# A change to a kernel

A Trainium2 kernel in Tile. Each change is traced through the code before it is run; then its result is given, and at the end why.

## The inputs

From the reference program:

~~~python
D_MODEL = 1024
BATCH = 1
SEQ = 1024
DEPTH = 1
N_META = 16
EPS = 1e-6
N_BRANCH = 4
POOL_WINDOWS = (2, 4, 8, 16)
POOL_GROUP = 64
POOL_W = POOL_GROUP * 4
MLA_HEADS = 8
QK_NOPE = 64
QK_ROPE = 32
V_DIM = 64
Q_RANK = 256
KV_RANK = 128
ROPE_THETA = 10000.0
MLA_W = MLA_HEADS * V_DIM
Q_BLOCK = 128
CONF_W = 256
CONF_K = 31
SC_W = 256
SC_K = 3
IN_SPLITS = (POOL_W, POOL_W,
             Q_RANK, KV_RANK, QK_ROPE, MLA_W,
             2 * CONF_W, CONF_W,
             3 * SC_W, SC_W,
             N_BRANCH * D_MODEL)
IN_W = sum(IN_SPLITS)
N_MEM = 256
D_MIX = D_MODEL
ML_HEADS = 4
ML_DH = D_MIX // 2 // ML_HEADS
ML_W = ML_HEADS * ML_DH
ML_CHUNK = 64
CONV_W = 4
FX_HEADS = 8
FX_DH = (D_MIX - ML_W) // FX_HEADS
FX_W = FX_HEADS * FX_DH
X_HEADS = 4
X_DH = D_MODEL // X_HEADS
D_FF = 4 * D_MODEL
IN_SIZES = (2 * ML_W, ML_W, ML_W, ML_HEADS, ML_HEADS, FX_W, FX_W, FX_W, FX_HEADS)
IN_COLS = 4 * ML_W + 2 * ML_HEADS + 3 * FX_W + FX_HEADS
def setup_inputs(seed=0):
    out = dict(first_inputs(seed))
    for name, value in second_inputs(seed + 1).items():
        if name != "x":
            out[name + "_2"] = value
    return out
def setup_inputs(seed=0):
    import zlib
    import numpy as np
    out = dict(_drawn_inputs(seed))
    spreads = {}
    factors = {'gate_bias': 8.0,
     'q_norm_g': 8.0,
     'kv_norm_g': 8.0,
     'conf_dw_b': 4.3,
     'conf_ln_g': 2.965,
     'conf_ln_b': 7.571,
     'ml_conv_b_2': 8.0,
     'ml_b_i_2': 64.0,
     'ml_b_f_2': 42.072,
     'fx_b_f_2': 34.928,
     'ln_x_2': 6.886,
     'ln_mem_2': 4.911}
    for name, (base, spread) in spreads.items():
        noise = np.random.default_rng([zlib.crc32(name.encode()), seed]).standard_normal(out[name].shape)
        drawn = base * np.exp(spread * noise) if base else spread * noise
        out[name] = __import__('jax').numpy.asarray(drawn.astype(out[name].dtype))
    for name, factor in factors.items():
        out[name] = (out[name] * factor).astype(out[name].dtype)
    return out
~~~

## The kernel

This version passes the check below. Parts that the changes do not touch are left out, as marked.

~~~python
import math
from contextlib import ExitStack
import numpy as np
import concourse.bass as bass
import concourse.tile as tile
from concourse import mybir
from concourse.masks import make_identity
F32 = mybir.dt.float32
F32R = mybir.dt.float32r
BF16 = mybir.dt.bfloat16
AF = mybir.ActivationFunctionType
ALU = mybir.AluOpType
AX = mybir.AxisListType
PSUM = bass.MemoryType.PSUM
DRAM = bass.MemoryType.DRAM
D = 1024
S = 1024
META = 16
L = S + META
EPS = 1e-6
NEG = -1.0e30
SLOTS = {"B": (1056, 38), "S2": (512, 14), "S1": (256, 10), "st": (16, 24), "P": (512, 8)}
PV, PG, CQ, CKV, KR, MG, CA, CGATE, CG, SB, SC, SX, SG, GL = (
    0, 256, 512, 768, 896, 928, 1440, 1696, 1952, 2208, 2464, 2720, 2976, 3232)
MQ, MK, MV, MO, MI, MF, FQ, FK, FV, FF = 0, 512, 1024, 1536, 2048, 2052, 2056, 2568, 3080, 3592
def pieces(n):
    k = -(-n // 512)
    base = (n // k) // 2 * 2
    out, o = [], 0
    for i in range(k):
        w = base if i < k - 1 else n - o
        out.append((o, w))
        o += w
    assert max(w for _, w in out) <= 512
    return out
def weave(main, fill):
    n = 0
    for i, m in enumerate(main):
        m()
        while n * len(main) < (i + 1) * len(fill):
            fill[n]()
            n += 1
    for f in fill[n:]:
        f()
def interleave(a, b):
    s = [((i + 0.5) / len(x), x[i]) for x in (a, b) for i in range(len(x))]
    return [f for _, f in sorted(s, key=lambda t: t[0])]
# ... lines 48 to 50 left out
    def __init__(self, eng, mem):
        self.eng, self.mem = eng, mem
    def __getattr__(self, f):
        fn = getattr(self.eng, f)
        def call(*args, **kw):
            ins = fn(*args, **kw)
            self.mem.touched(ins, args, kw)
            return ins
        return call
class Mem:
    def __init__(self, tc, sb, pp, last):
        self.tc, self.sb, self.pp = tc, sb, pp
        self.last = last
        self.now = 0
        self.owner = {}
        self.use = []
        self.slot_of = []
        self.log = []
        self.free = {c: list(range(n)) for c, (_, n) in SLOTS.items()}
        self.dies = {}
        self.first = {}
        self.pending = {}
        self.ring = 0
        if last is not None:
            for b, t in enumerate(last):
                self.dies.setdefault(t, []).append(b)
    def new(self, cls, dt, nm):
# ... lines 78 to 96 left out
        t = pool.tile([128, w], dt, tag=f"{cls}{s}", bufs=1, name=f"{nm}_{b}")
        self.owner[t.tensor.name] = b
        return t
    def touched(self, ins, args, kw):
# ... lines 101 to 107 left out
        for b in bufs:
# ... lines 109 to 112 left out
            if b in self.pending:
                self.tc.add_manual_dep(i, self.pending.pop(b), mybir.DependencyInfo(
# ... lines 115 to 122 left out
class X:
    def __init__(self, ker, nk, meta=False):
        self.ker, self.nk, self.t = ker, nk, {}
        self.n = (512 + (META if meta else 0), 512)
        self.off = (META if meta else 0, 0)
    def bufs(self, c, b):
        if (c, b) not in self.t:
            self.t[c, b] = tuple(self.ker.R(2 * self.n[c], nm) for nm in ("xh", "xl"))
        return self.t[c, b]
    def get(self, c, k):
        n = self.n[c]
        return tuple(t[:, (k % 2) * n:(k % 2) * n + n] for t in self.bufs(c, k // 2))
    def main(self, c, k):
        return tuple(t[:, self.off[c]:] for t in self.get(c, k))
    def tok(self, t, k):
        return tuple(v[:, 128 * (t % 4):128 * (t % 4) + 128] for v in self.main(t // 4, k))
class Panel:
    def __init__(self, ker, w, c0, x, evac, fin=None):
        self.ker, self.src, self.x, self.evac, self.fin = ker, (w, c0), x, evac, fin
        self.w, self.left = None, 2
    def step(self, c):
        k = self.ker
        if self.w is None:
            self.w = k.wT(*self.src)
        ps = k.ps()
        k.gemm_T(ps, self.w, self.x, c)
        self.evac(slice(512 * c, 512 * c + 512), ps)
        self.left -= 1
        if not self.left and self.fin is not None:
            self.fin()
    def steps(self):
        return [lambda: self.step(0), lambda: self.step(1)]
class Attend:
    def __init__(self, ker, c, scores, v, nm, bias, y, fin=None):
        self.ker, self.c, self.scores, self.v, self.nm, self.bias, self.y, self.fin = (
            ker, c, scores, v, nm, bias, y, fin)
        self.P = []
    def after(self, prev):
        s = [lambda: self.softmax(0), lambda: self.softmax(1)]
        if prev is not None:
            s += prev.rest()
        return s
    def rest(self):
        return [self.transposes, self.values]
    def softmax(self, j):
        k = self.ker
        act, dve, pool = k.act, k.dve, k.pool
        u = 2 * self.c + j
# ... lines 171 to 177 left out
        for i, (o, w) in enumerate(pc):
# ... lines 179 to 181 left out
            if self.bias is not None:
                m = p[:, o:o + w]
            elif i == len(pc) - 1:
                m = k.mask[:, 512 - w:]
            if m is not None:
# ... lines 187 to 190 left out
            pss.append(ps)
        dve.tensor_reduce(out=rs[:, 0:1], in_=mx[:, :len(pc)], axis=AX.X, op=ALU.max, negate=True)
        for i, (o, w) in enumerate(pc):
            act.activation(out=p[:, o:o + w], in_=pss[i], func=AF.Exp, bias=rs[:, 0:1], accum_out=sm[:, i:i + 1])
        if len(pc) > 1:
            dve.tensor_reduce(out=rs[:, 1:2], in_=sm[:, :len(pc)], axis=AX.X, op=ALU.add)
            dve.reciprocal(rs[:, 2:3], rs[:, 1:2])
        else:
# ... lines 199 to 201 left out
    def transposes(self):
        k, c, nm, P = self.ker, self.c, self.nm, self.P
        if nm:
            ps = k.ps()
            for j in range(2):
                k.tr(ps[:nm, j * 128:(j + 1) * 128], P[j][:, :nm])
            self.pm = (k.S1(dt=F32R)[:nm], k.S1(dt=F32R)[:nm])
            k.split_ps(self.pm[0], self.pm[1], ps[:nm, :256])
        self.PT = []
        for b in range(c + 1):
            th, tl = k.S2(dt=F32R), k.S2(dt=F32R)
            ps = k.ps()
            o = 0
            for kk in (2 * b, 2 * b + 1):
                for j in range(2):
                    if kk > 2 * c + j:
                        continue
                    k.tr(ps[:, o:o + 128], P[j][:, nm + kk * 128:nm + kk * 128 + 128])
                    o += 128
            k.split_ps(th[:, :o], tl[:, :o], ps[:, :o])
            self.PT.append((th[:, :256], tl[:, :256], 0))
            self.PT.append((th[:, 256:o], tl[:, 256:o], 512 - o))
        self.P = None
    def values(self):
        k, c, PT, V = self.ker, self.c, self.PT, self.v()
        ps = k.ps()
        h0, l0, _ = PT[0]
        k.mm(ps[:, :256], V[0], h0, True, False)
        if self.nm:
            k.mm(ps[:, :256], V[8], self.pm[0], False, False)
            k.mm(ps[:, :256], V[8], self.pm[1], False, False)
        for kk in range(1, 2 * c + 2):
            h, l, z = PT[kk]
            k.mm(ps[:, z:256], V[kk], h, False, False)
            k.mm(ps[:, z:256], V[kk], l, False, False)
        k.mm(ps[:, :256], V[0], l0, False, True)
        y = self.y()[:, 256 * c:256 * c + 256]
        t = k.S2()
        k.act.activation(out=t[:64, :256], in_=ps[64:128, :256], func=AF.Copy)
        k.act.activation(out=t[:64, 256:], in_=ps[:64, :256], func=AF.Copy)
        k.pool.tensor_tensor(out=y, in0=t[:64, :256], in1=t[:64, 256:], op=ALU.add)
        if self.fin is not None:
            self.fin()
class OutProj:
    def __init__(self, ker, x, w, resid, save, g, dst, post_g=None):
        self.ker, self.x, self.w, self.resid, self.save, self.g, self.dst = ker, x, w, resid, save, g, dst
        self.post_g, self.o, self.wt, self.done = post_g, {}, {}, set()
    def load(self, half):
        self.wt[half] = self.ker.tok_half(self.w, half)
    def tile(self, t, half):
        if (t, half) in self.done:
            return
        self.done.add((t, half))
        k = self.ker
        if half not in self.wt:
            self.load(half)
        ps = k.tok_tile(self.x, self.wt[half], t)
        if t not in self.o:
            self.o[t] = k.B(nm="o")
        k.act.activation(out=self.o[t][:, 512 * half:512 * half + 512], in_=ps, func=AF.Copy)
    def sums(self, c):
        k, o = self.ker, self.o
        for t in range(4 * c, 4 * c + 4):
            r = k.B(nm="res")
            k.sp.dma_start(r, self.resid[t])
            if self.post_g is not None:
                ss = k.st(1)
                k.sumsq(o[t], ss)
                rs = k.rstd(ss, D)
                k.dve.scalar_tensor_tensor(out=o[t], in0=o[t], scalar=rs, in1=self.gb, op0=ALU.mult, op1=ALU.mult)
            k.dve.tensor_tensor(out=o[t], in0=o[t], in1=r, op=ALU.add)
        return k.norm4([o[t] for t in range(4 * c, 4 * c + 4)], self.save, c)
    def run(self, fill):
        k = self.ker
        if self.post_g is not None:
            self.gb = k.B(nm="gb")
            k.sp.dma_start(self.gb, self.post_g.partition_broadcast(128))
        for t in range(8):
            self.tile(t, 0)
        for t in range(4):
            self.tile(t, 1)
        hn = self.sums(0)
        for t in range(4, 8):
            self.tile(t, 1)
        for f in k.to_T(hn, self.dst, 0, self.g):
            f()
        hn = self.sums(1)
        fill()
        for f in k.to_T(hn, self.dst, 1, self.g):
            f()
class Ker:
    def __init__(self, ctx, tc, a, out, last):
        self.tc, self.nc, self.a, self.out = tc, tc.nc, a, out
        nc = tc.nc
        self.sb = ctx.enter_context(tc.tile_pool(name="sb", bufs=1))
        pp = ctx.enter_context(tc.tile_pool(name="pp", bufs=1, space=PSUM))
        self.dr = ctx.enter_context(tc.tile_pool(name="dr", bufs=1, space=DRAM))
        self.mem = Mem(tc, self.sb, pp, last)
        self.pe, self.act, self.dve, self.pool, self.sp = (
            Eng(e, self.mem) for e in (nc.tensor, nc.scalar, nc.vector, nc.gpsimd, nc.sync))
        self.small = False
        self.lo = self.dve
        self.n = 0
    def name(self, s):
        self.n += 1
        return f"{s}_{self.n}"
    def B(self, dt=F32, w=1024, nm="b"):
        return self.mem.new("B", dt, nm)[:, :w]
    def R(self, w=1024, nm="r"):
        return self.mem.new("B", F32R, nm)[:, :w]
    def S2(self, w=512, dt=F32):
        return self.mem.new("S2", dt, "s2")[:, :w]
    def S1(self, w=256, dt=F32):
        return self.mem.new("S1", dt, "s1")[:, :w]
    def C(self, w, dt=F32, nm="c"):
        nm = self.name(nm)
        return self.sb.tile([128, w], dt, tag=nm, bufs=1, name=nm)
    def st(self, w=16):
        return self.mem.new("st", F32, "st")[:, :w]
    def ps(self):
        return self.mem.new("P", F32, "ps")
    def ws(self):
        return self.mem.new("B", F32, "ws")[:, :1024]
    def wr(self):
        return self.mem.new("B", F32R, "wr")[:, :1024]
    def split_sb(self, hi, lo, src):
        self.pool.tensor_scalar(out=hi, in0=src, scalar1=0.0, scalar2=1.0, op0=ALU.add, op1=ALU.mult)
        self.lo.tensor_tensor(out=lo, in0=src, in1=hi.bitcast(F32), op=ALU.subtract)
    def split_ps(self, hi, lo, src, scale=None):
        if scale is None:
            self.act.activation(out=hi, in_=src, func=AF.Copy)
            self.dve.tensor_tensor(out=lo, in0=src, in1=hi.bitcast(F32), op=ALU.subtract)
        else:
            self.act.activation(out=hi, in_=src, func=AF.Copy, scale=scale)
            self.dve.scalar_tensor_tensor(out=lo, in0=src, scalar=scale, in1=hi.bitcast(F32),
                                          op0=ALU.mult, op1=ALU.subtract)
    def mm(self, out, lhsT, rhs, start, stop):
        self.pe.matmul(out, lhsT, rhs, start=start, stop=stop)
    def mm3(self, out, ah, al, bh, bl, start, stop):
        self.mm(out, ah, bh, start, False)
        self.mm(out, ah, bl, False, False)
        self.mm(out, al, bh, False, stop)
    def tr(self, out, in_):
        p = in_.partition_size() if hasattr(in_, "partition_size") else in_.shape[0]
        self.pe.transpose(out, in_, self.ident[:p, :p])
    def wT(self, w, c0, nk=8, k0=0, n=128):
        m = 512 // n if self.small else 1024 // n
        out = []
        for a in range(0, nk, m):
            b = min(nk - a, m)
            s, h, l = (t[:, :b * n] for t in ((self.ws(), self.wr(), self.wr()) if b * n > 512 else
                                              (self.S2(), self.S2(dt=F32R), self.S2(dt=F32R))))
            self.sp.dma_start(s.rearrange("p (k c) -> p k c", k=b),
                              w[(k0 + a) * 128:(k0 + a + b) * 128, c0:c0 + n].rearrange("(k p) c -> p k c", p=128))
            self.split_sb(h, l, s)
            out += [(h[:, k * n:k * n + n], l[:, k * n:k * n + n]) for k in range(b)]
        return out
    def gemm_T(self, ps, w, x, c, o=0, n=512):
        for k, (wh, wl) in enumerate(w):
            xh, xl = x.get(c, k)
            self.mm3(ps[:, :n], wh, wl, xh[:, o:o + n], xl[:, o:o + n], k == 0, k == len(w) - 1)
    def rstd(self, ss, n, w=1):
        p = ss.shape[0]
        r = self.st(w)[:p]
        self.pool.tensor_scalar(out=r, in0=ss, scalar1=1.0 / n, scalar2=EPS, op0=ALU.mult, op1=ALU.add)
        r2 = self.st(w)[:p]
        self.pool.tensor_tensor(out=r2, in0=r, in1=self.mhalf[:p, :w], op=ALU.pow)
        return r2
    def sumsq(self, src, acc):
        j = self.junk[:src.shape[0], :src.shape[1]]
        self.act.activation(out=j, in_=src, func=AF.Square, accum_out=acc)
    def normalize(self, x):
        ss = self.st(1)
        self.sumsq(x, ss)
        r = self.rstd(ss, D)
        self.dve.tensor_scalar(out=x, in0=x, scalar1=r, scalar2=None, op0=ALU.mult)
    def to_T(self, hn, dst, c, g):
        def step(k):
            ps = self.ps()
            for j in range(4):
                self.tr(ps[:, j * 128:(j + 1) * 128], hn[j][:, k * 128:(k + 1) * 128])
            h, l = dst.main(c, k)
            self.split_ps(h, l, ps, g[:, k:k + 1])
        return [lambda k=k: step(k) for k in range(8)]
    def to_X(self, x):
        d = X(self, len(x))
        for c in range(2):
            for k, t in enumerate(x):
                h, l = d.get(c, k)
                self.split_sb(h, l, t[:, 512 * c:512 * c + 512])
        return d
# ... lines 393 to 428 left out
        ps = self.ps()
# ... lines 430 to 434 left out
    def block1(self):
        a, act, dve, pool = self.a, self.act, self.dve, self.pool
        w_in = a["w_in"][0]
        hT = self.hT = X(self, 8, True)
        def load(c):
            hn = []
            for j in range(4):
                i = 4 * c + j
                x = self.B(nm="x")
                self.sp.dma_start(x, a["x"][0, i * 128:(i + 1) * 128])
                hn.append(x)
            return hn
# ... lines 447 to 489 left out
        def latent_T(c):
            for b in range(3):
                ps = self.ps()
                for j in range(4):
                    self.tr(ps[:, j * 128:(j + 1) * 128], ln[4 * c + j][:, b * 128:(b + 1) * 128])
                if b < 2:
                    self.split_ps(*cqT.get(c, b), ps, qg[:, b:b + 1])
                else:
                    o = META + 512 * c
                    self.split_ps(ckvT[0][:, o:o + 512], ckvT[1][:, o:o + 512], ps, kg[:, 0:1])
# ... lines 500 to 558 left out
        def gate(f):
            self.sp.dma_start(mgd[f], self.silu_proj(MG + f * 128))
        weave([lambda i=i: latent(i) for i in range(4)], self.to_T(x1, hT, 1, g))
# ... lines 562 to 575 left out
        for key, t in hT.t.items():
            keep[key] = []
            for v in t:
                d = self.dr.tile(list(v.shape), F32, name=(nm := self.name("hs")), tag=nm)
# ... lines 580 to 583 left out
        def reload(c):
            for b in range(4):
                for v, d in zip(hT.bufs(c, b), keep[c, b]):
                    self.pool.dma_start(v, d)
# ... lines 588 to 617 left out
            def keys(i, o, n):
                wkh, wkl = d["wkv"]
                d["k"] = kT[2 * (p % 2):2 * (p % 2) + 2]
                ps = self.ps()
                self.mm3(ps[:, :n], wkh[:, hs], wkl[:, hs], ckvT[0][:, o:o + n], ckvT[1][:, o:o + n],
                         True, True)
                for e in range(2):
                    self.split_ps(d["k"][e][0][:64, o:o + n], d["k"][e][1][:64, o:o + n], ps[64 * e:64 * e + 64, :n])
# ... lines 626 to 694 left out
                def scores(ps, u, o, w, e=e, d=d):
                    q, k = d["q"][e], d["k"][e]
                    qs = slice(128 * u, 128 * u + 128)
                    self.mm3(ps, q[0][:, qs], q[1][:, qs], k[0][:, o:o + w], k[1][:, o:o + w], True, True)
# ... lines 699 to 718 left out
    def w1(self, c0):
        return self.wT(self.a["w_in"][0], c0)
    def proj(self, c0, full=False, w=None):
        w = w or self.w1(c0)
        if full:
            cut = ((0, 0, 264, 0), (0, 264, 264, 264), (1, 0, 512, 528))
        else:
            cut = ((0, META, 512, 0), (1, 0, 512, 512))
        for c, o, n, dst in cut:
            ps = self.ps()
            self.gemm_T(ps, w, self.hT, c, o, n)
            yield dst, n, ps[:, :n]
    def silu_proj(self, c0, w=None):
        t = self.B(nm="silu")
        for o, n, ps in self.proj(c0, w=w):
            self.act.activation(out=t[:, o:o + n], in_=ps, func=AF.Silu)
        return t
# ... lines 736 to 775 left out
    def finish(self, y, g):
        for f in range(2):
            self.dve.tensor_tensor(out=y[f], in0=y[f], in1=g[f], op=ALU.mult)
        return self.to_X(y)
    def pool_branch(self):
# ... lines 781 to 783 left out
        def values(f, w):
            v = self.B(w=L, nm="pv")
            for o, n, ps in self.proj(PV + 128 * f, True, w):
                act.activation(out=v[:, o:o + n], in_=ps, func=AF.Copy)
            return v
# ... lines 789 to 813 left out
        def mix(f, w, x):
            y = self.B(nm="py")
            for c in range(2):
                ps = self.ps()
                sl = slice(512 * c, 512 * c + 512)
                self.mm3(ps, *w, x[0][:, sl], x[1][:, sl], True, True)
                act.activation(out=y[:, sl], in_=ps, func=AF.Copy, scale=ps_col[:, f:f + 1])
            return y
        v1 = values(1, self.w1(PV + 128))
# ... lines 823 to 831 left out
    def sc_branch(self):
# ... lines 833 to 835 left out
        for f in range(2):
            u = self.B(w=L, nm="scu")
            for o, n, ps in self.proj(SC + 128 * f, True):
                act.activation(out=u[:, o:o + n], in_=ps, func=AF.Copy)
            for o, n, ps in self.proj(SX + 128 * f, True):
                dve.tensor_tensor(out=u[:, o:o + n], in0=ps, in1=u[:, o:o + n], op=ALU.mult)
            yy = self.B(nm="scy")
# ... lines 843 to 852 left out
    def conf_a(self):
        y, z = [], []
        cut = ((0, 0, 264, 0), (0, 264, 264, 264), (1, 0, 512, 528))
        def step(f, c0, i):
            if f == 0 and c0 == CGATE and i == 0:
                z.extend(self.B(w=L, nm="cz") for _ in range(2))
            if i == 0:
# ... lines 860 to 866 left out
            else:
                self.dve.scalar_tensor_tensor(out=zz, in0=zz, scalar=1.0, in1=ps, op0=ALU.add, op1=ALU.mult)
        st = [lambda f=f, c0=c0, i=i: step(f, c0, i) for f in range(2) for c0 in (CGATE, CA) for i in range(3)]
        return y, z, st
    def conf_conv(self, conf):
# ... lines 872 to 887 left out
    def conf_b(self, conf):
# ... lines 889 to 896 left out
            yh.append(h)
            yl.append(l)
        mu = self.B(nm="mu")
        for c in range(2):
            sl = slice(512 * c, 512 * c + 512)
            ps = self.ps()
            for f in range(2):
                self.mm(ps, self.ones_r, yh[f][:, sl], f == 0, False)
                self.mm(ps, self.ones_r, yl[f][:, sl], False, f == 1)
            act.activation(out=mu[:, sl], in_=ps, func=AF.Copy, scale=1.0 / 256)
        g = [self.silu_proj(CG, wg[0])]
        sq = []
        for f in range(2):
            dve.tensor_tensor(out=y[f], in0=y[f], in1=mu, op=ALU.subtract)
            t = self.B(nm="sq")
            act.activation(out=t, in_=y[f], func=AF.Square)
            h, l = self.R(), self.R()
            self.split_sb(h, l, t)
            sq.append((h, l))
        var = mu
        for c in range(2):
            sl = slice(512 * c, 512 * c + 512)
            ps = self.ps()
            for f in range(2):
                self.mm(ps, self.ones_r, sq[f][0][:, sl], f == 0, False)
                self.mm(ps, self.ones_r, sq[f][1][:, sl], False, f == 1)
            dve.tensor_scalar(out=var[:, sl], in0=ps, scalar1=1.0 / 256, scalar2=EPS, op0=ALU.mult, op1=ALU.add)
        g.append(self.silu_proj(CG + 128, wg[1]))
        act.activation(out=var, in_=var, func=AF.Sqrt)
        dve.reciprocal(var, var)
        for f in range(2):
            dve.tensor_tensor(out=y[f], in0=y[f], in1=var, op=ALU.mult)
            act.activation(out=y[f], in_=y[f], func=AF.Silu, scale=lg[:, f:f + 1], bias=lb[:, f:f + 1])
        return self.finish(y, g)
    def tok_half(self, w, half):
        wt = []
        for k in range(0, 8, 2):
            s = self.ws()
            self.sp.dma_start(s.rearrange("p (k c) -> p k c", k=2),
                              w[k * 128:(k + 2) * 128, 512 * half:512 * half + 512]
                              .rearrange("(k p) c -> p k c", p=128))
            h, l = self.R(nm="wh"), self.R(nm="wl")
            self.split_sb(h, l, s)
            wt += [(h[:, :512], l[:, :512]), (h[:, 512:], l[:, 512:])]
        return wt
    def tok_tile(self, x, wt, t):
        ps = self.ps()
        for k in range(8):
            self.mm3(ps, *x.tok(t, k), *wt[k], k == 0, k == 7)
        return ps
    def norm4(self, x, save, c):
        hn = []
        for j in range(4):
            if save is not None:
                self.sp.dma_start(save[4 * c + j], x[j])
            ss = self.st(1)
            self.sumsq(x[j], ss)
            r = self.rstd(ss, D)
            h = self.B(nm="hn")
            self.dve.tensor_scalar(out=h, in0=x[j], scalar1=r, scalar2=None, op0=ALU.mult)
            hn.append(h)
        return hn
    def dram_tiles(self, n, shape, dt=F32):
        return [self.dr.tile(shape, dt, name=(nm := self.name("dr")), tag=nm) for _ in range(n)]
    def mem_kv(self, part):
        a = self.a
        w = a["w_xkv_2"][0]
        mt = []
        out = self.dram_tiles(2, [128, 1024])
        if part == 0:
            self.mk = out
        else:
            self.mv = out
        def norm():
            hn = []
            for i in range(2):
                x = self.B(nm="mem")
                self.sp.dma_start(x, a["mem_2"][0, i * 128:(i + 1) * 128])
                self.normalize(x)
                hn.append(x)
            g = self.col["ln_mem_2"]
            for k in range(8):
                if k % 4 == 0:
                    h, l = self.R(nm="mmh"), self.R(nm="mml")
                ps = self.ps()
                for i in range(2):
                    self.tr(ps[:, i * 128:(i + 1) * 128], hn[i][:, k * 128:(k + 1) * 128])
                sl = slice(256 * (k % 4), 256 * (k % 4) + 256)
                self.split_ps(h[:, sl], l[:, sl], ps[:, :256], g[:, k:k + 1])
                mt.append((h[:, sl], l[:, sl]))
        def keys(f):
            ps = self.ps()
            for k, (wh, wl) in enumerate(self.wT(w, f * 128)):
                self.mm3(ps[:, :256], wh, wl, *mt[k], k == 0, k == 7)
            t = self.S1()
            self.act.activation(out=t, in_=ps[:, :256], func=AF.Copy)
            self.sp.dma_start(self.mk[f // 4][:, 256 * (f % 4):256 * (f % 4) + 256], t)
        pss = []
        def values(half, k):
            if k == 0:
                pss[:] = self.ps(), self.ps()
            for j, (wh, wl) in enumerate(self.wT(w, 1024 + 512 * half, nk=2, k0=k, n=512)):
                for t in range(2):
                    sl = slice(128 * t, 128 * t + 128)
                    self.mm3(pss[t], mt[k + j][0][:, sl], mt[k + j][1][:, sl], wh, wl, k + j == 0, k + j == 7)
            if k == 6:
                for t in range(2):
                    v = self.S2()
                    self.act.activation(out=v, in_=pss[t], func=AF.Copy)
                    self.sp.dma_start(self.mv[t][:, 512 * half:512 * half + 512], v)
        return [norm] + ([lambda f=f: keys(f) for f in range(8)] if part == 0 else
                         [lambda h=h, k=k: values(h, k) for h in range(2) for k in range(0, 8, 2)])
    def gates2(self):
        a, act, dve = self.a, self.act, self.dve
# ... lines 1011 to 1021 left out
        def mul(c):
            ps = self.ps()[:16]
            self.gemm_T(ps, [(wh[:, 16 * k:16 * k + 16], wl[:, 16 * k:16 * k + 16]) for k in range(8)], self.h2, c)
            t = self.S2()[:16]
            act.activation(out=t, in_=ps, func=AF.Copy)
            ps = self.ps()[:, :64]
            for j in range(4):
                self.tr(ps[:, 16 * j:16 * j + 16], t[:, 128 * j:128 * j + 128])
            dve.tensor_tensor(out=z[:, 4 * c:4 * c + 4], in0=ps.rearrange("p (t c) -> p t c", t=4),
                              in1=b.rearrange("p (o c) -> p o c", o=1).to_broadcast([128, 4, 16]), op=ALU.add)
        return mul, lambda: self.gates2_rest(z)
    def gates2_rest(self, z):
        act, dve, pool = self.act, self.dve, self.pool
# ... lines 1035 to 1050 left out
        ps = self.ps()[:, :96]
        self.mm(ps, self.tri_r, qh, True, False)
        for s in range(1, 8):
            for v in (qh, ql):
                self.mm(ps[:, 12 * s:], self.ones_r, v[:, :96 - 12 * s], False, False)
        self.mm(ps, self.tri_r, ql, False, True)
        cs = self.cs = self.C(96)
        act.activation(out=cs, in_=ps, func=AF.Copy)
        c3 = cs.rearrange("p (t c) -> p t c", t=8)
        u = self.u = self.C(96)
# ... lines 1061 to 1064 left out
        for c in range(2):
            ps = self.ps()
            for j in range(4):
                t = 4 * c + j
                self.tr(ps[:12, 128 * j:128 * j + 128], u[:, 12 * t:12 * t + 12])
            act.activation(out=rows[:, 512 * c:512 * c + 512], in_=ps[:12], func=AF.Copy)
        mx = self.B(nm="gmx")[:4]
        dve.tensor_tensor_scan(mx, rows[:4], rows[:4], 0.0, ALU.max, ALU.max)
# ... lines 1073 to 1078 left out
        ps = self.ps()[:, :32]
# ... lines 1080 to 1090 left out
        def copy(nm):
            def f(sl, ps):
                if nm not in r:
                    r[nm] = self.B(nm="m" + nm)
                act.activation(out=r[nm][:, sl], in_=ps, func=AF.Copy)
            return f
        def gate(sl, ps):
            if "o" not in r:
                r["o"] = self.B(nm="mo")
            o = r["o"][:, sl]
            act.activation(out=o, in_=ps, func=AF.Tanh, scale=0.5)
            pool.tensor_scalar(out=o, in0=o, scalar1=0.5, scalar2=0.5, op0=ALU.mult, op1=ALU.add)
# ... lines 1103 to 1118 left out
        def vals():
            r["V"] = []
            for b in range(2):
                ps = self.ps()
                for j in range(4):
                    t = 4 * b + j
                    self.tr(ps[:, j * 128:(j + 1) * 128], r["v"][:, t * 128:(t + 1) * 128])
                v = self.R(4 * 258, nm="mv").rearrange("p (t c) -> p t c", t=4)
                self.split_ps(v[:, :, :128], v[:, :, 130:], ps.rearrange("p (t c) -> p t c", t=4))
                dve.tensor_copy(v[:, :, 128:130], self.ones_r.bitcast(F32)[:, :8].rearrange("p (t c) -> p t c", t=4))
                r["V"] += [v[:, j] for j in range(4)]
        ps = [Panel(self, w, MQ + 128 * h, self.h2, copy("zq"), lambda: conv("q", h)),
              Panel(self, w, MK + 128 * h, self.h2, copy("zk"), lambda: conv("k", 4 + h)),
              Panel(self, w, MV + 128 * h, self.h2, copy("v")),
              Panel(self, w, MO + 128 * h, self.h2, gate)]
        return ps, vals, r
    def ml_head(self, h, r):
        act, dve, pool = self.act, self.dve, self.pool
        W = {}
        g = {}
        def start():
            mb, me, mo = self.B(nm="mb"), self.B(nm="me"), self.S2()
            self.sp.dma_start(mb, self.negM[h].partition_broadcast(128))
            mb4 = mb.rearrange("p (t c) -> p t c", t=4)
            pool.affine_select(out=me.rearrange("p (t c) -> p t c", t=4), in_=mb4, pattern=[[0, 4], [1, 256]],
                               compare_op=ALU.is_ge, fill=NEG, base=0, channel_multiplier=-1)
            pool.affine_select(out=mo.rearrange("p (t c) -> p t c", t=4), in_=mb4[:, :, 128:],
                               pattern=[[0, 4], [1, 128]], compare_op=ALU.is_ge, fill=NEG, base=0,
                               channel_multiplier=-1)
            g.update(mb=mb, me=me, mo=mo, num=self.B(nm="num"), den=self.st(8))
# ... lines 1149 to 1206 left out
    def ml_out(self, h, num, o):
        dve = self.dve
        g = self.col["ml_norm_2"]
        for b in range(2):
            ps = self.ps()
            for j in range(4):
                t = 4 * b + j
                self.tr(ps[:, j * 128:(j + 1) * 128], num[:, t * 128:(t + 1) * 128])
            sl = slice(512 * b, 512 * b + 512)
            dve.scalar_tensor_tensor(out=o[:, sl], in0=ps, scalar=g[:, h:h + 1], in1=o[:, sl], op0=ALU.mult,
                                     op1=ALU.mult)
        self.sp.dma_start(self.cat[h], o)
    def fx_proj(self, p):
# ... lines 1220 to 1222 left out
        A, Z = slice(0, 64), slice(64, 128)
        def q(sl, ps):
            if "q" not in r:
                r["q"] = [self.R(nm="fq"), self.R(nm="fq")]
            for e, (hp, lp) in enumerate(((A, Z), (Z, A))):
                act.activation(out=r["q"][e][hp, sl], in_=ps[hp], func=AF.Copy, scale=0.125)
                dve.scalar_tensor_tensor(out=r["q"][e][lp, sl], in0=ps[hp], scalar=0.125,
                                         in1=r["q"][e][hp, sl].bitcast(F32), op0=ALU.mult, op1=ALU.subtract)
        def k(sl, ps):
            if "k" not in r:
                r["k"] = [self.R(nm="fk"), self.R(nm="fk")]
                r["kl"] = self.R(nm="fkl")
            for e, (hp, lp) in enumerate(((A, Z), (Z, A))):
                act.activation(out=r["k"][e][hp, sl], in_=ps[hp], func=AF.Copy)
                dve.tensor_tensor(out=r["kl"][hp, sl], in0=ps[hp], in1=r["k"][e][hp, sl].bitcast(F32),
                                  op=ALU.subtract)
                dve.tensor_copy(r["k"][e][lp, sl], r["k"][e][hp, sl].bitcast(F32))
        def v(sl, ps):
            if "vt" not in r:
                r["vt"] = self.B(nm="fvt")
                r["v"] = [[], []]
            act.activation(out=r["vt"][:, sl], in_=ps, func=AF.Copy)
        def vals(b):
            ps = self.ps()
            for j in range(4):
                t = 4 * b + j
                self.tr(ps[:, j * 128:(j + 1) * 128], r["vt"][:, t * 128:(t + 1) * 128])
            t = self.R(nm="fv").rearrange("p (t c) -> p t c", t=8)
            self.split_ps(t[:, :, :64], t[:, :, 64:], ps.rearrange("p (t c) -> p t c", t=8))
            for e in range(2):
                r["v"][e] += [t[:, 2 * j + e] for j in range(4)]
# ... lines 1254 to 1257 left out
    def fx_heads(self, p, r, prev, fin):
# ... lines 1259 to 1261 left out
        def start(e):
            if e == 0:
                y["y"] = self.B(nm="fy")
            y[e] = self.B(nm="ncb")
            self.sp.dma_start(y[e], self.negc[2 * p + e].partition_broadcast(128))
# ... lines 1267 to 1269 left out
            def scores(ps, u, o, w, e=e, hr=hr):
                qs = slice(128 * u, 128 * u + 128)
                self.mm(ps, r["q"][e][:, qs], r["k"][e][:, o:o + w], True, False)
                self.mm(ps, r["q"][e][hr, qs], r["kl"][hr, o:o + w], False, True)
            def bias(u, d, e=e, h=h):
                n = 128 * (u + 1)
                pool.tensor_scalar(out=d, in0=y[e][:, :n], scalar1=self.cs[:, 12 * u + 4 + h:12 * u + 5 + h], scalar2=1.0,
                                   op0=ALU.add, op1=ALU.mult)
                pool.affine_select(out=d[:, n - 128:], in_=d[:, n - 128:], pattern=[[-1, 128]],
                                   compare_op=ALU.is_ge, fill=NEG, base=0, channel_multiplier=1)
# ... lines 1280 to 1285 left out
        return st, prev
    def cross(self, first):
        act, dve, pool = self.act, self.dve, self.pool
        qT = self.xq
# ... lines 1290 to 1320 left out
        def transposes(d):
            d["ph"], d["pl"] = self.R(nm="xph"), self.R(nm="xpl")
            for kt in range(2):
                ps = self.ps()
                for u in range(4):
                    self.tr(ps[:, u * 128:(u + 1) * 128], d["p"][:, 256 * u + 128 * kt:256 * u + 128 * kt + 128])
                sl = slice(512 * kt, 512 * kt + 512)
                self.split_ps(d["ph"][:, sl], d["pl"][:, sl], ps)
        def values(h, c, d):
            for f in range(2):
                ps = self.ps()
                vs = slice(256 * h + 128 * f, 256 * h + 128 * f + 128)
                for kt in range(2):
                    sl = slice(512 * kt, 512 * kt + 512)
                    self.mm3(ps, V[kt][0][:, vs], V[kt][1][:, vs], d["ph"][:, sl], d["pl"][:, sl], kt == 0, kt == 1)
                self.split_ps(*oT.get(c, 2 * h + f), ps)
# ... lines 1337 to 1348 left out
    def xq_panel(self, f):
        t = (self.R(nm="xqh"), self.R(nm="xql"))
        self.xq.append(t)
        return Panel(self, self.a["w_xq_2"][0], 128 * f, self.h3,
                     lambda sl, ps: self.split_ps(t[0][:, sl], t[1][:, sl], ps, 0.0625))
    def ff1_panel(self, f):
        act, dve, pool = self.act, self.dve, self.pool
        h, l = self.R(nm="uh"), self.R(nm="ul")
        def evac(sl, ps):
            e = self.S2()
            act.activation(out=e, in_=ps, func=AF.Relu)
            pool.tensor_tensor(out=e, in0=e, in1=e, op=ALU.mult)
            act.activation(out=h[:, sl], in_=e, func=AF.Copy)
            dve.tensor_tensor(out=l[:, sl], in0=e, in1=h[:, sl].bitcast(F32), op=ALU.subtract)
        return Panel(self, self.a["w_ff1_2"][0], 128 * f, self.h4, evac), (h, l)
    def ffn(self, x, first):
        dve = self.dve
        w2 = self.a["w_ff2_2"][0]
        G = 2
        for b in range(32 // G):
            u = []
            for i in range(G):
                f = G * b + i
                if f < len(first):
                    u.append(first[f])
                else:
                    pn, t = self.ff1_panel(f)
                    for st in pn.steps():
                        st()
                    u.append(t)
            wt = []
            for i in range(G):
                f = G * b + i
# ... lines 1382 to 1384 left out
                self.split_sb(h, l, s)
                wt.append((h, l))
            for t in range(8):
                ts_ = slice(128 * t, 128 * t + 128)
                for half in range(2):
                    hs = slice(512 * half, 512 * half + 512)
                    ps = self.ps()
                    for i in range(G):
                        self.mm3(ps, u[i][0][:, ts_], u[i][1][:, ts_], wt[i][0][:, hs], wt[i][1][:, hs],
                                 i == 0, i == G - 1)
                    dve.tensor_tensor(out=x[t][:, hs], in0=ps, in1=x[t][:, hs], op=ALU.add)
                if b == 32 // G - 1:
                    self.final(x[t], t)
    def final(self, x, t):
        ss = self.st(1)
        self.sumsq(x, ss)
        r = self.rstd(ss, D)
        self.dve.scalar_tensor_tensor(out=x, in0=x, scalar=r, in1=self.lnf, op0=ALU.mult, op1=ALU.mult)
        self.sp.dma_start(self.out[0, t * 128:(t + 1) * 128], x)
    def wr2(self):
        return self.R(nm="w2")
    def run(self):
# ... lines 1407 to 1409 left out
        self.h2 = X(self, 8)
        x1 = self.dram_tiles(8, [128, 1024])
        xin = [a["x"][0, t * 128:(t + 1) * 128] for t in range(8)]
        op = OutProj(self, self.m, a["w_o"][0], xin, x1, self.col["ln1_2"], self.h2, a["post_norm_g"][0])
        mul, rest = self.gates2()
        pn, vals, r = self.ml_proj(0)
        def fill():
            mul(0)
            for q in pn[:3]:
                q.step(0)
        op.run(fill)
        mul(1)
        for q in pn[:3]:
# ... lines 1423 to 1426 left out
        vals()
        self.cat = self.dram_tiles(8, [128, 1024])
        late = []
        for h in range(4):
            self.mem.ring = 6 if h < 3 else 0
            st = self.ml_head(h, r)
            main = st[:2] + late[:1] + st[2:4] + late[1:2] + st[4:6] + late[2:] + st[6:-3]
            late = st[-3:]
            if h < 3:
                pn, vals, r = self.ml_proj(h + 1)
                fill = [f for q in pn for f in q.steps()] + [vals]
            else:
                fill, r = self.fx_proj(0)
            weave(main, fill)
        prev = None
        cat = X(self, 8)
        x2 = self.dram_tiles(8, [128, 1024])
        self.h3 = X(self, 8)
        op = OutProj(self, cat, a["w_out_2"][0], x1, x2, self.col["ln_x_2"], self.h3)
        for p in range(4):
            def fin(c, y, p=p):
                if p < 3:
                    if c == 3:
                        self.sp.dma_start(self.cat[4 + p], y)
                elif c % 2:
                    self.split_sb(*cat.get(c // 2, 7), y[:, 256 * (c - 1):256 * (c + 1)])
            main, prev = self.fx_heads(p, r, prev, fin)
            main = main[:2] + late[:1] + main[2:4] + late[1:2] + main[4:6] + late[2:] + main[6:]
            late = []
            if p < 3:
                fill, r = self.fx_proj(p + 1)
                self.small = True
                weave(main, fill)
                self.small = False
                continue
            def load(c, k):
                s = self.ws()
                n = 2 if k < 6 else 1
                for j in range(n):
                    self.sp.dma_start(s[:, 512 * j:512 * j + 512], self.cat[k + j][:, 512 * c:512 * c + 512])
                if n == 2:
                    self.split_sb(*cat.bufs(c, k // 2), s)
                else:
                    self.split_sb(*cat.get(c, k), s[:, :512])
            main += prev.rest()
            n = len(main) - 7
            self.small = True
            weave(main[:n], [lambda c=c, k=k: load(c, k) for c in range(2) for k in range(0, 8, 2)]
                       + [lambda: op.load(0)])
            self.small = False
            weave(main[n:], [lambda t=t: op.tile(t, 0) for t in range(4)])
        self.xq = []
        first = [None] * 3
        def fill():
            for f in range(3):
                first[f] = self.xq_panel(f)
                first[f].step(0)
        op.run(fill)
        for q in first:
            q.step(1)
        oT, late = self.cross(first)
        self.h4 = X(self, 8)
        op = OutProj(self, oT, a["w_xo_2"][0], x2, None, self.col["ln2_2"], self.h4)
        for f in late:
            f()
        pn = []
        def fill():
            for f in range(2):
                pn.append(self.ff1_panel(f))
                pn[f][0].step(0)
        op.run(fill)
        for q, _ in pn:
            q.step(1)
        self.lnf = self.B(nm="lnf")
        self.sp.dma_start(self.lnf, a["ln_f_2"].partition_broadcast(128))
        self.ffn(op.o, [t for _, t in pn])
def build(tc, a, out, last=None):
    with ExitStack() as ctx:
        k = Ker(ctx, tc, a, out, last)
        k.run()
        if last is None:
            raise Stop(k.mem.use, k.mem.log)
def lifetimes(make):
    try:
        make(None)
    except Stop as e:
        return e.args[0]
_INS = ["x", "meta_tokens", "pre_norm_g", "w_in", "gate_bias", "pool_w", "pool_scale", "w_out_pool", "q_norm_g",
        "w_uq", "kv_norm_g", "w_ukv", "w_out_mla", "conf_dw_w", "conf_dw_b", "conf_ln_g", "conf_ln_b", "w_out_conf",
        "sc_dw_w", "w_out_sc", "w_o", "post_norm_g", "mem_2", "ln1_2", "w_in_2", "ml_conv_w_2", "ml_conv_b_2",
        "ml_b_i_2", "ml_b_f_2", "ml_norm_2", "fx_b_f_2", "w_out_2", "ln_x_2", "ln_mem_2", "w_xq_2", "w_xkv_2",
        "w_xo_2", "ln2_2", "w_ff1_2", "w_ff2_2", "ln_f_2"]
def rope_consts():
    inv = (1.0 / (np.float32(10000.0) ** (np.arange(0, 32, 2, dtype=np.float32) / np.float32(32)))).astype(np.float32)
    ang = np.arange(L, dtype=np.float32)[:, None] * inv[None, :]
    cos, sin = np.cos(ang).astype(np.float32), np.sin(ang).astype(np.float32)
# ... lines 1523 to 1533 left out
def kernel(**inputs):
# ... lines 1535 to 1538 left out
    def make(last):
        nc = _bacc.Bacc("TRN2", target_bir_lowering=False, num_devices=1)
        a = {n: nc.dram_tensor(f"in_{n}_dram", v.shape, mybir.dt.from_np(v.dtype), kind="ExternalInput").ap()
             for n, v in given.items()}
        out = nc.dram_tensor("out_0_dram", (1, S, D), F32, kind="ExternalOutput").ap()
        with tile.TileContext(nc, schedule_with_timeline_sim=True) as tc:
            build(tc, a, out, last)
        return nc
# ... lines 1547 to 1550 left out
~~~

## The check

Each version is built for the chip and then run in the instruction-level simulator with its race detector on. The run must end, and the outputs must be finite and agree with the reference within bounds. A version can fail by a data race, a semaphore race, a deadlock, NaN or inf, wrong values, a read of memory that it has not written, or a refusal by the build. The simulator fills memory that was never written with NaN and refuses most reads of bytes that still belong to an earlier tile. Tile gives a tile its slot at its first write; tiles of one tag take their slots in the order in which the code first writes them, while other ready work may be reordered; a deadlock over slots is found when the kernel is built. The race detector takes semaphore waits and drains, with what follows from them, as order. Queue order serves between TensorE's matmuls and transposes, except in the row-tile case below; on another engine it does not order a compute instruction's write after an earlier compute instruction's read, whatever the distance. It also counts as data races, when nothing orders them, two engines on one PSUM bank and 32-partition quadrant, reads included; two matmuls from different row tiles of one tiling mode into one bank and quadrant; and two Pool instructions in which different Q7 cores both read or both write the same 16 partitions, the cores being counted from each operand's start partition. A wait on an engine's compute instruction covers its earlier compute instructions. Most reads of SBUF or PSUM bytes last written under another tensor's name are refused, padding included.

## Change 1, to the kernel above

~~~diff
--- before.py
+++ after.py
@@ -245,20 +245,31 @@
 class OutProj:
     def __init__(self, ker, x, w, resid, save, g, dst, post_g=None):
         self.ker, self.x, self.w, self.resid, self.save, self.g, self.dst = ker, x, w, resid, save, g, dst
-        self.post_g, self.o, self.wt, self.done = post_g, {}, {}, set()
+        self.post_g, self.o, self.wt, self.part = post_g, {}, {}, {}
     def load(self, half):
         self.wt[half] = self.ker.tok_half(self.w, half)
+    def begin(self, t):
+        k = self.ker
+        ps = k.tok_tile(self.x, self.wt[0], t, 0, 7)
+        s = k.S2()
+        k.act.activation(out=s, in_=ps, func=AF.Copy)
+        self.part[t] = k.dram_tiles(1, [128, 512])[0]
+        k.sp.dma_start(self.part[t], s)
     def tile(self, t, half):
-        if (t, half) in self.done:
-            return
-        self.done.add((t, half))
         k = self.ker
         if half not in self.wt:
             self.load(half)
-        ps = k.tok_tile(self.x, self.wt[half], t)
+        first = half == 0 and t in self.part
+        ps = k.tok_tile(self.x, self.wt[half], t, 7 if first else 0)
         if t not in self.o:
             self.o[t] = k.B(nm="o")
-        k.act.activation(out=self.o[t][:, 512 * half:512 * half + 512], in_=ps, func=AF.Copy)
+        o = self.o[t][:, 512 * half:512 * half + 512]
+        if first:
+            s = k.S2()
+            k.sp.dma_start(s, self.part[t])
+            k.dve.tensor_tensor(out=o, in0=ps, in1=s, op=ALU.add)
+        else:
+            k.act.activation(out=o, in_=ps, func=AF.Copy)
     def sums(self, c):
         k, o = self.ker, self.o
         for t in range(4 * c, 4 * c + 4):
@@ -939,10 +950,10 @@
             self.split_sb(h, l, s)
             wt += [(h[:, :512], l[:, :512]), (h[:, 512:], l[:, 512:])]
         return wt
-    def tok_tile(self, x, wt, t):
+    def tok_tile(self, x, wt, t, k0=0, k1=8):
         ps = self.ps()
-        for k in range(8):
-            self.mm3(ps, *x.tok(t, k), *wt[k], k == 0, k == 7)
+        for k in range(k0, k1):
+            self.mm3(ps, *x.tok(t, k), *wt[k], k == k0, k == k1 - 1)
         return ps
     def norm4(self, x, save, c):
         hn = []
@@ -1469,12 +1480,11 @@
                 else:
                     self.split_sb(*cat.get(c, k), s[:, :512])
             main += prev.rest()
-            n = len(main) - 7
-            self.small = True
-            weave(main[:n], [lambda c=c, k=k: load(c, k) for c in range(2) for k in range(0, 8, 2)]
-                       + [lambda: op.load(0)])
-            self.small = False
-            weave(main[n:], [lambda t=t: op.tile(t, 0) for t in range(4)])
+            weave(main[:5], [lambda k=k: load(0, k) for k in range(0, 6, 2)] + [lambda: op.load(0)])
+            fill = [lambda: load(0, 6)] + [lambda t=t: op.begin(t) for t in range(4)]
+            fill += [lambda k=k: load(1, k) for k in range(0, 8, 2)]
+            fill += [lambda t=t: op.begin(t) for t in range(4, 8)]
+            weave(main[5:], fill)
         self.xq = []
         first = [None] * 3
         def fill():
~~~

### Trace

1. The diff in order.
- `OutProj.__init__`: `done` becomes the dict `part`.
- New `begin(t)`: `tok_tile(..., t, 0, 7)` takes one PSUM slot (class P), one S2 slot, and a new DRAM tile [128,512]. A Copy and a store follow.
- `tile`: the skip by `done` goes. With a part present, only k=7 is computed, the part is loaded into an S2, and VectorE adds it.
- `tok_tile`: k range `k0..k1`, with start and stop flags tied to the ends.
- `run`, p == 3: `weave(main[:5], ...)` with three loads and `op.load(0)`, then `weave(main[5:], ...)` with 13 fills. `self.small` stays False.

2. Accumulation flags. `begin` uses k = 0..6. `k == k0` gives start at k=0 on the first matmul of `mm3`, and `k == k1 - 1` gives stop at k=6 on the third. In `tile` the call is `tok_tile(x, wt[0], t, 7)`, so k0=7 and k1=8: one `mm3` with start on its first matmul and stop on its third. Each group owns a whole 512-column fp32 bank, 2 KiB. The Trainium skill (PSUM page) says a first-matmul flag clears the whole bank on the touched quadrants. Could it clear a neighbour's bits? `ps()` gives [128,512] tiles, so no second group sits in the bank. The other calls keep 0 and 8, hence the old flags.

3. Is every k counted once for half 0? Fills 1..4 begin t=0..3 and fills 9..12 begin t=4..7, so `part` holds all eight. Later `op.run` calls `tile(t, 0)` for t=0..7 and adds k=7 to the stored k=0..6. For half 1, `first` is False because `half == 0` fails, so all eight k are taken. The sum differs from the old one only by fp32 regrouping.

4. Does removing `done` repeat or lose a tile? The printed calls of `tile` are now only those in `run`: eight for half 0, four plus four for half 1. The early calls for t=0..3 went with the weave. In the other OutProj objects `part` stays empty, so their path is unchanged.

5. Is `self.wt[0]` there when `begin` runs? The first weave has 5 mains and 4 fills. After main[0], 0·5 < 4 runs load(0,0); after main[1], 5 < 8 runs load(0,2); after main[2], 10 < 12 runs load(0,4); after main[3], 15 < 16 runs `op.load(0)`. The first `begin` is in the second weave, so no KeyError.

6. Are the cat operands of `begin(0..3)` written? `tok(t,k)` reads `get(0,k)` for k=0..6. load(0,0), load(0,2) and load(0,4) fill both halves of buffers 0..2, and load(0,6) fills the first half of buffer 3. In the second weave, 31 mains would follow if `main` has 36 entries; this length is inferred, since `fx_heads` is partly left out. The first main runs and then `0*31 < 13` issues fill[0], load(0,6). begin(0) comes later in the list. For t=4..7 the fills 5..8 load half 1, before fills 9..12. k=7 is in the second half of buffer 3 and is not read by `begin`.

7. Is DRAM `cat[6]` stored before load(0,6)? It comes from `fin` of p=2 at c == 3, called by `prev.values`. `after(prev)` returns softmax, softmax, transposes, values, so the values step is index 3, or 4 behind one start step, or 5 behind two. load(0,6) runs after main[5] has been executed. The store therefore precedes the load in trace order in each of these arrangements, and Tile orders the DRAM tile. load(0,4) needs `cat[5]`, whose values step ran in p=2. `cat[0..3]` come from ML heads, of which only the last head's late parts ran in p=0. The exact list in `fx_heads` is left out.

8. k=7 timing. `fin` at p=3 writes `cat.get(c // 2, 7)` for odd c. These writes belong to main or `prev.rest()`, all done before `op.run`, where `tile` reads k=7. `weave` runs every main. The second-half writes and the first-half reads share a tile but not bytes.

9. B slots (38). The earlier `op.load(0)` holds 8 buffers (four `wh`, four `wl`) from main[3]. Then cat half 0 holds 6, with one `ws` passing. That makes 15, beside p=3's q 2, k 2, kl 1, v 2, y, ncb and the probability tiles, plus the old pair's v, y and P: near 31. `h2` has no user after the last `fx_proj`. The fourth load of cat half 1 falls after i+1 > 8·31/13 = 19.1, main[24], giving 16 + 8 = 24 held. The old code reached the same 24 before main[n:], then added four `o` tiles while heads were still running. The new code takes no `o` until `run`, so its late peak is lower. In `run`, at most 16 + 8 + 8 = 32 at the last `tile(t, 0)`; `wt[0]` is dead before `load(1)`. `new` is left out, so an exact total cannot be formed.

10. S2 slots (14). `transposes` at c=3 holds 8 S2 until `values`, which takes one more. `begin` adds one that dies at its store. Pairs p<3 weave `wT` in small mode, which takes two batches of h and l plus a stage: more than the one added here. The p=3 fills call no `wT`, so does dropping `small` alter anything? In the printed code only `wT` reads it, and neither `load` nor `tok_half` calls it.

11. Slot deadlock. Each slot is a tag with bufs=1, and a buffer is reused after its recorded last use. The recording pass executes the same order, including `begin`, so lifetimes match. The names `dr_N` are unique, and no DRAM slot is shared.

12. Operands of the new instructions. Copy on ScalarE: PSUM to fp32 SBUF, legal. The add on VectorE has `in0=ps` in PSUM and `in1=s` in SBUF, one PSUM tensor as the PSUM page of the Trainium skill demands. The DMAs move fp32 [128,512] between SBUF and DRAM on the sync queue, with no cast and no PSUM.

13. Order of store and reload. `sp.dma_start(self.part[t], s)` then `sp.dma_start(s, self.part[t])` share a queue. The Trainium skill (DMA page) says a queue does not order a read after an earlier write; a completion semaphore is needed. `part[t]` is a Tile DRAM tile, with a whole-tile write then a whole-tile read, so the dependency is tracked and a wait emitted. All 512 columns are written, so no unwritten byte is read. The S2 reuse after the store is held by the tile's release.

14. Weighing. Flags, coverage of k, order of loads and engine rules all close. The riskiest new access is the read of `cat[6]` by load(0,6), now much earlier; the line that closes it is `return [self.transposes, self.values]` placed by `after`, with `weave` running main[5] before fill[0]. What remains is slot exhaustion in the unprinted `new`, which step 9 makes unlikely. The forecast is a pass.

Verdict before the run: it passes the check (chance of passing: 86 in 100).

### Result

The version passed the check.

## Why change 1 passed

A near version produced NaN or inf:

~~~text
NonfiniteError: dr_60_10537 has 65536 nan elements, 100%
~~~

From that version to this one:

~~~diff
--- before.py
+++ after.py
@@ -1481,11 +1481,9 @@
                     self.split_sb(*cat.get(c, k), s[:, :512])
             main += prev.rest()
-            for k in range(0, 8, 2):
-                load(0, k)
-            op.load(0)
-            fill = [lambda t=t: op.begin(t) for t in range(4)]
+            weave(main[:5], [lambda k=k: load(0, k) for k in range(0, 6, 2)] + [lambda: op.load(0)])
+            fill = [lambda: load(0, 6)] + [lambda t=t: op.begin(t) for t in range(4)]
             fill += [lambda k=k: load(1, k) for k in range(0, 8, 2)]
             fill += [lambda t=t: op.begin(t) for t in range(4, 8)]
-            weave(main, fill)
+            weave(main[5:], fill)
         self.xq = []
         first = [None] * 3
~~~

The fragile place is the read of `self.cat[6]` by `load(0, 6)`. For p=2, `fin` stores `self.cat[4 + p]` only at `c == 3`, and it is called from `values`. `after(prev)` carries that `values` step into the main list of p=3 through `s += prev.rest()`. Tile can only make a load wait for a store that the code has already issued.

This version puts `load(0, 6)` first in the second fill list, so `weave(main[5:], fill)` issues it after `main[5]`, behind the carried `values`. The earlier weave loads only `cat[0]` to `cat[5]`, whose stores were issued before p=3 began. The exact position of the step in `fx_heads` is left out; the pass agrees with it.

The near version ran `for k in range(0, 8, 2): load(0, k)` before any entry of `main`. `cat[6]` then had no writer yet, and unwritten memory holds NaN. `begin(t)` multiplies k=6 into its partial sum and stores it. The 65536 elements in the message equal 128 × 512, the size of the slice `self.cat[k + j][:, 512 * c:512 * c + 512]` that `load(0, 6)` reads from `cat[6]`, and also the shape of `self.part[t]`. The count does not tell the two apart; the read of `cat[6]` comes first, and either way the NaN starts there. The deciding rule comes from the check's text (unwritten memory is NaN) and the code's issue order.

On a chip. No chip run of this version is shown, and a pass in the simulator leaves that open.

The trace in hindsight. The forecast was right. Step 7 decided it: it placed the store of `cat[6]` in the carried `values` and `load(0, 6)` after `main[5]`, which is the order that the near version breaks. The recount agrees: four fills land on main[0] to main[3], 8·31/13 is 19.1, which gives main[24], and the B count holds 16 + 8. Steps 6, 7 and 9 rest on the left-out `fx_heads` for the length 36 and the start steps, and "near 31" in step 9 is an estimate. The result settles the doubt about slots in the unprinted `new` and the position of `values` for this build.

To carry over. When DRAM reloads are moved earlier in a woven schedule, find the step that issues each store, including steps deferred from the previous trip, and check that it is issued before the load.
